# Slot assignment for the context activations staged in layer 0's down projection

A Trainium2 kernel in Tile, reviewed for correctness before it was run.

## The reference

~~~python
import math
import jax, jax.numpy as jnp
from jax import lax
import numpy as np
D_MODEL = 1024
BATCH = 1
SEQ = 1024
DEPTH = 2
GRID_W = 64
CTX_LEN = 256
HEAD_DIM = 64
A_HEADS = 8
A_KV_HEADS = 2
A_GROUP = A_HEADS // A_KV_HEADS
B_HEADS = 8
NA_ROWS = 8
NA_COLS = 16
Q_BLOCK = 128
ROPE_THETA = 10000.0
MLA_HEADS = 16
MLA_Q_LORA = 768
MLA_KV_LORA = 256
MLA_NOPE_DIM = 64
MLA_ROPE_DIM = 32
MLA_V_DIM = 64
D_FF = 2816
CONV_WIDTH = 3
N_MOD = 6
EPS = 1e-6
DEEPNORM_ALPHA = (2 * DEPTH) ** 0.25
DEEPNORM_BETA = (8 * DEPTH) ** -0.25
HEAD_SCALE = HEAD_DIM ** -0.5
MLA_SCALE = (MLA_NOPE_DIM + MLA_ROPE_DIM) ** -0.5
_A_Q = A_HEADS * HEAD_DIM
_A_KV = A_KV_HEADS * HEAD_DIM
_B_W = B_HEADS * HEAD_DIM
EVEN_IN_DIM = _A_Q + 2 * _A_KV + 3 * _B_W
EVEN_SPLITS = (_A_Q, _A_Q + _A_KV, _A_Q + 2 * _A_KV, _A_Q + 2 * _A_KV + _B_W, _A_Q + 2 * _A_KV + 2 * _B_W)
EVEN_OUT_DIM = (A_HEADS + B_HEADS) * HEAD_DIM
ODD_IN_DIM = MLA_Q_LORA + MLA_KV_LORA + MLA_ROPE_DIM
ODD_OUT_DIM = MLA_HEADS * MLA_V_DIM
kernel_name = 'hybrid_gqa_natten_mla_convglu_dit'
def _layer_norm(x, g, b):
    xf = x.astype(jnp.float32)
    mu = jnp.mean(xf, axis=-1, keepdims=True)
    var = jnp.mean(jnp.square(xf - mu), axis=-1, keepdims=True)
    return ((xf - mu) * lax.rsqrt(var + EPS) * g + b).astype(x.dtype)
def _rms_norm(x, g):
    xf = x.astype(jnp.float32)
    return (xf * lax.rsqrt(jnp.mean(jnp.square(xf), axis=-1, keepdims=True) + EPS) * g).astype(x.dtype)
def _axial_rope(length, rot_dim, dtype):
    pos = jnp.arange(length, dtype=jnp.int32)
    rows = (pos // GRID_W).astype(jnp.float32)
    cols = (pos % GRID_W).astype(jnp.float32)
    axis_dim = rot_dim // 2
    inv = ROPE_THETA ** (-jnp.arange(0, axis_dim, 2, dtype=jnp.float32) / axis_dim)
    ang = jnp.concatenate([rows[:, None] * inv, cols[:, None] * inv], axis=-1)
    return jnp.cos(ang).astype(dtype), jnp.sin(ang).astype(dtype)
def _rope(x, cos, sin):
    xp = x.reshape(x.shape[:-1] + (x.shape[-1] // 2, 2))
    x1, x2 = xp[..., 0], xp[..., 1]
    return jnp.stack([x1 * cos - x2 * sin, x1 * sin + x2 * cos], axis=-1).reshape(x.shape)
def _heads(t, n, d):
    b, length, _ = t.shape
    return t.reshape(b, length, n, d).transpose(0, 2, 1, 3)
def _merge_heads(t):
    b, h, length, d = t.shape
    return t.transpose(0, 2, 1, 3).reshape(b, length, h * d)
def _dense_attention(q, k, v, kc, vc, scale):
    b, g, r, length, dk = q.shape
    nb = length // Q_BLOCK
    qb = jnp.moveaxis(q.reshape(b, g, r, nb, Q_BLOCK, dk), 3, 0)
    def one_block(qblk):
        s = jnp.concatenate([jnp.einsum('bgrqd,bgkd->bgrqk', qblk, k),
                             jnp.einsum('bgrqd,bgcd->bgrqc', qblk, kc)], axis=-1)
        p = jax.nn.softmax(s.astype(jnp.float32) * scale, axis=-1).astype(v.dtype)
        return (jnp.einsum('bgrqk,bgkd->bgrqd', p[..., :length], v)
                + jnp.einsum('bgrqc,bgcd->bgrqd', p[..., length:], vc))
    o = lax.map(one_block, qb)
    return jnp.moveaxis(o, 0, 3).reshape(b, g, r, length, -1)
def _context_attention(q, k, v, scale):
    s = jnp.einsum('bgrqd,bgkd->bgrqk', q, k).astype(jnp.float32) * scale
    p = jax.nn.softmax(s, axis=-1).astype(v.dtype)
    return jnp.einsum('bgrqk,bgkd->bgrqd', p, v)
def _neighbourhood_attention(q, k, v, kc, vc, rpb, scale):
    b, h, length, d = q.shape
    rows = length // GRID_W
    wr = min(NA_ROWS, rows)
    qg = q.reshape(b, h, rows, GRID_W, d)
    kg = k.reshape(b, h, rows, GRID_W, d)
    vg = v.reshape(b, h, rows, GRID_W, d)
    col = jnp.arange(GRID_W, dtype=jnp.int32)
    col_start = jnp.clip(col - NA_COLS // 2, 0, GRID_W - NA_COLS)
    col_idx = col_start[:, None] + jnp.arange(NA_COLS, dtype=jnp.int32)[None, :]
    col_bias = rpb[:, :, col_idx - col[:, None] + (NA_COLS - 1)].astype(jnp.float32)
    n_nb = wr * NA_COLS
    def one_row(args):
        r, q_row = args
        rs = jnp.clip(r - wr // 2, 0, rows - wr)
        k_win = lax.dynamic_slice_in_dim(kg, rs, wr, axis=2)[:, :, :, col_idx]
        v_win = lax.dynamic_slice_in_dim(vg, rs, wr, axis=2)[:, :, :, col_idx]
        row_off = rs + jnp.arange(wr, dtype=jnp.int32) - r + (NA_ROWS - 1)
        bias = col_bias[:, row_off].transpose(0, 2, 1, 3)
        s_nb = jnp.einsum('bhqd,bhrqkd->bhqrk', q_row, k_win).astype(jnp.float32) * scale + bias[None]
        s_ctx = jnp.einsum('bhqd,bhcd->bhqc', q_row, kc).astype(jnp.float32) * scale
        p = jax.nn.softmax(jnp.concatenate([s_nb.reshape(b, h, GRID_W, n_nb), s_ctx], axis=-1), axis=-1).astype(v.dtype)
        p_nb = p[..., :n_nb].reshape(b, h, GRID_W, wr, NA_COLS)
        return (jnp.einsum('bhqrk,bhrqkd->bhqd', p_nb, v_win)
                + jnp.einsum('bhqc,bhcd->bhqd', p[..., n_nb:], vc))
    out = lax.map(one_row, (jnp.arange(rows, dtype=jnp.int32), jnp.moveaxis(qg, 2, 0)))
    return jnp.moveaxis(out, 0, 2).reshape(b, h, length, d)
def _even_mixer(h, hc, w_in, q_gain, k_gain, rpb, w_out, need_ctx):
    b, length, _ = h.shape
    cos, sin = _axial_rope(length, HEAD_DIM, h.dtype)
    def project(t):
        qa, ka, va, qb, kb, vb = jnp.split(t @ w_in, EVEN_SPLITS, axis=-1)
        return (_rms_norm(_heads(qa, A_HEADS, HEAD_DIM), q_gain),
                _rms_norm(_heads(ka, A_KV_HEADS, HEAD_DIM), k_gain),
                _heads(va, A_KV_HEADS, HEAD_DIM),
                _heads(qb, B_HEADS, HEAD_DIM), _heads(kb, B_HEADS, HEAD_DIM), _heads(vb, B_HEADS, HEAD_DIM))
    qa, ka, va, qb, kb, vb = project(h)
    qac, kac, vac, qbc, kbc, vbc = project(hc)
    qa = _rope(qa, cos, sin)
    ka = _rope(ka, cos, sin)
    ya = _dense_attention(qa.reshape(b, A_KV_HEADS, A_GROUP, length, HEAD_DIM), ka, va, kac, vac,
                          HEAD_SCALE).reshape(b, A_HEADS, length, HEAD_DIM)
    yb = _neighbourhood_attention(qb, kb, vb, kbc, vbc, rpb, HEAD_SCALE)
    y = _merge_heads(jnp.concatenate([ya, yb], axis=1)) @ w_out
    yc = None
    if need_ctx:
        lc = hc.shape[1]
        yac = _context_attention(qac.reshape(b, A_KV_HEADS, A_GROUP, lc, HEAD_DIM), kac, vac,
                                 HEAD_SCALE).reshape(b, A_HEADS, lc, HEAD_DIM)
        ybc = _context_attention(qbc[:, :, None], kbc, vbc, HEAD_SCALE)[:, :, 0]
        yc = _merge_heads(jnp.concatenate([yac, ybc], axis=1)) @ w_out
    return y, yc
def _odd_mixer(h, hc, w_in, cq_gain, ckv_gain, w_uq, w_ukv, w_out, need_ctx):
    b, length, _ = h.shape
    cos, sin = _axial_rope(length, MLA_ROPE_DIM, h.dtype)
    def compress(t):
        c_q, c_kv, k_r = jnp.split(t @ w_in, (MLA_Q_LORA, MLA_Q_LORA + MLA_KV_LORA), axis=-1)
        return _rms_norm(c_q, cq_gain), _rms_norm(c_kv, ckv_gain), k_r
    def up_q(c_q):
        return jnp.split(_heads(c_q @ w_uq, MLA_HEADS, MLA_NOPE_DIM + MLA_ROPE_DIM), (MLA_NOPE_DIM,), axis=-1)
    def up_kv(c_kv, k_r):
        k_nope, v = jnp.split(_heads(c_kv @ w_ukv, MLA_HEADS, MLA_NOPE_DIM + MLA_V_DIM), (MLA_NOPE_DIM,), axis=-1)
        k_shared = jnp.broadcast_to(k_r[:, None], k_nope.shape[:-1] + (MLA_ROPE_DIM,))
        return jnp.concatenate([k_nope, k_shared], axis=-1), v
    c_q, c_kv, k_r = compress(h)
    cc_q, cc_kv, kc_r = compress(hc)
    q_nope, q_rope = up_q(c_q)
    q = jnp.concatenate([q_nope, _rope(q_rope, cos, sin)], axis=-1)
    k, v = up_kv(c_kv, _rope(k_r, cos, sin))
    kc, vc = up_kv(cc_kv, kc_r)
    y = _merge_heads(_dense_attention(q[:, :, None], k, v, kc, vc, MLA_SCALE)[:, :, 0]) @ w_out
    yc = None
    if need_ctx:
        qc = jnp.concatenate(up_q(cc_q), axis=-1)
        yc = _merge_heads(_context_attention(qc[:, :, None], kc, vc, MLA_SCALE)[:, :, 0]) @ w_out
    return y, yc
def _conv_ffn(h, w_up, conv_w, conv_b, w_down):
    gate, val = jnp.split(h @ w_up, 2, axis=-1)
    gate = lax.conv_general_dilated(gate, conv_w[:, None, :], (1,), ((CONV_WIDTH // 2, CONV_WIDTH // 2),),
                                    dimension_numbers=('NWC', 'WIO', 'NWC'), feature_group_count=D_FF) + conv_b
    return (jax.nn.silu(gate) * val) @ w_down
def _adaln(cond, w, b):
    return jnp.split(jax.nn.silu(cond) @ w + b, N_MOD, axis=-1)
def setup_inputs(seed: int = 0) -> dict:
    key = jax.random.key(seed)
    ks = iter(jax.random.split(key, 40))
    def nrm(shape, scale):
        return jax.random.normal(next(ks), shape, jnp.float32) * scale
    def gain(n):
        return 1.0 + nrm((n,), 0.1)
    d = D_MODEL
    return {
        'x': nrm((BATCH, SEQ, d), 1.0),
        'c': nrm((BATCH, d), 1.0),
        'ctx': nrm((BATCH, CTX_LEN, d), 1.0),
        'c_ctx': nrm((d,), 1.0),
        'l0_w_ada': nrm((d, N_MOD * d), 0.5 * d ** -0.5),
        'l0_b_ada': nrm((N_MOD * d,), 0.1),
        'l0_w_in': nrm((d, EVEN_IN_DIM), d ** -0.5),
        'l0_q_gain': gain(HEAD_DIM),
        'l0_k_gain': gain(HEAD_DIM),
        'l0_rpb': nrm((B_HEADS, 2 * NA_ROWS - 1, 2 * NA_COLS - 1), 0.5),
        'l0_w_out': nrm((EVEN_OUT_DIM, d), DEEPNORM_BETA * EVEN_OUT_DIM ** -0.5),
        'l0_ln1_g': gain(d),
        'l0_ln1_b': nrm((d,), 0.02),
        'l0_w_up': nrm((d, 2 * D_FF), d ** -0.5),
        'l0_conv_w': nrm((CONV_WIDTH, D_FF), CONV_WIDTH ** -0.5),
        'l0_conv_b': nrm((D_FF,), 0.02),
        'l0_w_down': nrm((D_FF, d), DEEPNORM_BETA * D_FF ** -0.5),
        'l0_ln2_g': gain(d),
        'l0_ln2_b': nrm((d,), 0.02),
        'l1_w_ada': nrm((d, N_MOD * d), 0.5 * d ** -0.5),
        'l1_b_ada': nrm((N_MOD * d,), 0.1),
        'l1_w_in': nrm((d, ODD_IN_DIM), d ** -0.5),
        'l1_cq_gain': gain(MLA_Q_LORA),
        'l1_ckv_gain': gain(MLA_KV_LORA),
        'l1_w_uq': nrm((MLA_Q_LORA, MLA_HEADS * (MLA_NOPE_DIM + MLA_ROPE_DIM)), MLA_Q_LORA ** -0.5),
        'l1_w_ukv': nrm((MLA_KV_LORA, MLA_HEADS * (MLA_NOPE_DIM + MLA_V_DIM)), MLA_KV_LORA ** -0.5),
        'l1_w_out': nrm((ODD_OUT_DIM, d), DEEPNORM_BETA * ODD_OUT_DIM ** -0.5),
        'l1_ln1_g': gain(d),
        'l1_ln1_b': nrm((d,), 0.02),
        'l1_w_up': nrm((d, 2 * D_FF), d ** -0.5),
        'l1_conv_w': nrm((CONV_WIDTH, D_FF), CONV_WIDTH ** -0.5),
        'l1_conv_b': nrm((D_FF,), 0.02),
        'l1_w_down': nrm((D_FF, d), DEEPNORM_BETA * D_FF ** -0.5),
        'l1_ln2_g': gain(d),
        'l1_ln2_b': nrm((d,), 0.02),
    }
def reference(x, c, ctx, c_ctx,
              l0_w_ada, l0_b_ada, l0_w_in, l0_q_gain, l0_k_gain, l0_rpb, l0_w_out, l0_ln1_g, l0_ln1_b,
              l0_w_up, l0_conv_w, l0_conv_b, l0_w_down, l0_ln2_g, l0_ln2_b,
              l1_w_ada, l1_b_ada, l1_w_in, l1_cq_gain, l1_ckv_gain, l1_w_uq, l1_w_ukv, l1_w_out, l1_ln1_g, l1_ln1_b,
              l1_w_up, l1_conv_w, l1_conv_b, l1_w_down, l1_ln2_g, l1_ln2_b):
    layers = (
        dict(w_ada=l0_w_ada, b_ada=l0_b_ada, w_in=l0_w_in, q_gain=l0_q_gain, k_gain=l0_k_gain, rpb=l0_rpb,
             w_out=l0_w_out, ln1_g=l0_ln1_g, ln1_b=l0_ln1_b, w_up=l0_w_up, conv_w=l0_conv_w, conv_b=l0_conv_b,
             w_down=l0_w_down, ln2_g=l0_ln2_g, ln2_b=l0_ln2_b),
        dict(w_ada=l1_w_ada, b_ada=l1_b_ada, w_in=l1_w_in, cq_gain=l1_cq_gain, ckv_gain=l1_ckv_gain,
             w_uq=l1_w_uq, w_ukv=l1_w_ukv, w_out=l1_w_out, ln1_g=l1_ln1_g, ln1_b=l1_ln1_b, w_up=l1_w_up,
             conv_w=l1_conv_w, conv_b=l1_conv_b, w_down=l1_w_down, ln2_g=l1_ln2_g, ln2_b=l1_ln2_b),
    )
    xc = ctx
    for i in range(DEPTH):
        p = layers[i]
        need_ctx = i < DEPTH - 1
        sh1, sc1, g1, sh2, sc2, g2 = [m[:, None, :] for m in _adaln(c, p['w_ada'], p['b_ada'])]
        csh1, csc1, cg1, csh2, csc2, cg2 = _adaln(c_ctx, p['w_ada'], p['b_ada'])
        h = x * (1.0 + sc1) + sh1
        hc = xc * (1.0 + csc1) + csh1
        if i % 2 == 0:
            y, yc = _even_mixer(h, hc, p['w_in'], p['q_gain'], p['k_gain'], p['rpb'], p['w_out'], need_ctx)
        else:
            y, yc = _odd_mixer(h, hc, p['w_in'], p['cq_gain'], p['ckv_gain'], p['w_uq'], p['w_ukv'],
                               p['w_out'], need_ctx)
        x = _layer_norm(DEEPNORM_ALPHA * x + g1 * y, p['ln1_g'], p['ln1_b'])
        h = x * (1.0 + sc2) + sh2
        x = _layer_norm(DEEPNORM_ALPHA * x + g2 * _conv_ffn(h, p['w_up'], p['conv_w'], p['conv_b'], p['w_down']),
                        p['ln2_g'], p['ln2_b'])
        if need_ctx:
            xc = _layer_norm(DEEPNORM_ALPHA * xc + cg1 * yc, p['ln1_g'], p['ln1_b'])
            hc = xc * (1.0 + csc2) + csh2
            xc = _layer_norm(DEEPNORM_ALPHA * xc + cg2 * _conv_ffn(hc, p['w_up'], p['conv_w'], p['conv_b'], p['w_down']),
                             p['ln2_g'], p['ln2_b'])
    return x
_drawn_inputs = setup_inputs
def setup_inputs(seed=0):
    import zlib
    import numpy as np
    out = dict(_drawn_inputs(seed))
    spreads = {}
    factors = {'ctx': 7.874,
     'c_ctx': 3.657,
     'l0_q_gain': 8.0,
     'l0_k_gain': 8.0,
     'l0_rpb': 64.0,
     'l0_ln1_b': 2.915,
     'l0_conv_b': 8.0,
     'l0_ln2_b': 2.888,
     'l1_cq_gain': 8.0,
     'l1_ckv_gain': 8.0,
     'l1_w_uq': 6.52,
     'l1_ln1_b': 2.758,
     'l1_conv_b': 36.669,
     'l1_ln2_b': 2.864}
    for name, (base, spread) in spreads.items():
        noise = np.random.default_rng([zlib.crc32(name.encode()), seed]).standard_normal(out[name].shape)
        drawn = base * np.exp(spread * noise) if base else spread * noise
        out[name] = __import__('jax').numpy.asarray(drawn.astype(out[name].dtype))
    for name, factor in factors.items():
        out[name] = (out[name] * factor).astype(out[name].dtype)
    return out
~~~

## The kernel before

This version deadlocked:

~~~text
DeadlockException: Deadlock detected!
Tile cr_0_0_15980 (needed by I-15981, InstDMACopy from kernel.py::1376) is waiting for a slot of tag 'acc256' of pool 'down0' (bufs=8); all of that tag's slots are held by acd0_2_0_15964, acd0_2_1_15966, acd0_2_2_15968, acd0_2_3_15970, acd0_2_4_15972, acd0_2_5_15974, acd0_2_6_15976, acd0_2_7_15978.
If the tiles on a line above must be live at the same time, raise bufs= for their tag or give some of them another tag.
  line 1883, in kernel: with _tile.TileContext(nc) as tc:
~~~

Parts that the change does not touch are left out, as marked.

~~~python
import heapq
import itertools
from contextlib import ExitStack
import concourse.bass as bass
import concourse.tile as tile
from concourse import mybir
from concourse.masks import make_identity
from concourse._compat import with_exitstack
F32 = mybir.dt.float32
F32R = mybir.dt.float32r
AF = mybir.ActivationFunctionType
ALU = mybir.AluOpType
AX = mybir.AxisListType
PSUM = bass.MemoryType.PSUM
DRAM = bass.MemoryType.DRAM
P = 128
D = 1024
KB = D // P
NX = 1024
NCTX = 256
NT = NX + NCTX
NTT = NT // P
FF = 2816
NF = FF // P
EPS = 1e-6
ALPHA = 4.0 ** 0.25
HEAD_SCALE = 0.125
MLA_SCALE = 96.0 ** -0.5
NEG = -1e30
CHUNKS = ((0, 512), (512, 512), (1024, 256))
WINDOWS = (0, 8, 24, 32)
GQA_SCHED = {
# ... lines 33 to 37 left out
NAT_SCHED = {
# ... lines 39 to 43 left out
MLA_SCHED = {
# ... lines 45 to 48 left out
def attention(tc, pa, pp, ident, mone, units, engines=("tensor", "scalar", "vector")):
# ... lines 50 to 52 left out
    psum = pp.tile([P, 4096], F32, name="psum")
# ... lines 54 to 63 left out
    def plan_context(i, u, sched):
# ... lines 65 to 67 left out
        st = pa.tile([P, 3, 4], F32, name=f"st_{name}", tag="stc", bufs=2)
# ... lines 69 to 82 left out
        def exponential(h):
            pt = probs[h] = pa.tile([P, 512], F32, name=f"p_{name}_{h}", tag="pc", bufs=2)
# ... lines 85 to 96 left out
        def transpose(h):
# ... lines 98 to 102 left out
            ph = pa.tile([P, 512], F32R, name=f"ph_{name}_{h}", tag="ph", bufs=5)
            pl = pa.tile([P, 512], F32R, name=f"pl_{name}_{h}", tag="pl", bufs=5)
# ... lines 105 to 116 left out
        def finish(h):
            tmp = pa.tile([64, 256], F32, name=f"avt_{name}_{h}", tag="avt", bufs=3)
# ... lines 119 to 127 left out
    def plan(i, u, sc):
# ... lines 129 to 135 left out
        st = pa.tile([P, 2, 8], F32, name=f"st_{name}", tag="st", bufs=6)
# ... lines 137 to 176 left out
        def probs(j):
            if pts[j] is None:
                pts[j] = pa.tile([P, NT], F32, name=f"p_{name}_{j}", tag="p", bufs=6)
# ... lines 180 to 243 left out
        def transpose(g):
# ... lines 245 to 250 left out
            ph = pa.tile([P, 512], F32R, name=f"ph_{nm}", tag="ph", bufs=5)
            pl = pa.tile([P, 512], F32R, name=f"pl_{nm}", tag="pl", bufs=5)
            parts[g] = (ph, pl)
            if g < ngp:
                raw = pa.tile([P, 512], F32, name=f"pr_{nm}", tag="pr", bufs=2)
# ... lines 256 to 285 left out
        def finish():
            tmp = pa.tile([64, 256], F32, name=f"avt_{name}", tag="avt", bufs=3)
# ... lines 288 to 290 left out
            if "parts" in u:
                y = pa.tile([P, 256], F32, name=f"y_{name}", tag="ys", bufs=2)[r0 : r0 + 64]
# ... lines 293 to 309 left out
    with tc.manual_schedule(engines={getattr(nc, e).engine for e in engines}):
        early = pa.tile([P, 2], F32, name="early", tag="early", bufs=1)
# ... lines 312 to 325 left out
def tile_hybrid_block(ctx: ExitStack, tc: tile.TileContext, *aps):
    nc = tc.nc
    A = dict(zip(_INS + _CONSTS, aps[:-1]))
# ... lines 329 to 348 left out
    cst = ctx.enter_context(tc.tile_pool(name="cst", bufs=1))
    dram = ctx.enter_context(tc.tile_pool(name="dram", bufs=1, space=DRAM))
    ident = cst.tile([P, P], F32, name="ident")
    make_identity(nc, ident)
    mhalf = cst.tile([P, 8], F32, name="mhalf")
    nc.gpsimd.memset(mhalf, -0.5)
    mone = cst.tile([P, 2], F32, name="mone")
    nc.gpsimd.memset(mone, -1.0)
    ones = cst.tile([P, 2], F32, name="ones")
    nc.gpsimd.memset(ones, 1.0)
    rowsel_f = cst.tile([P, 4], F32, name="rowsel_f")
# ... lines 360 to 362 left out
    rowsel = cst.tile([P, 4], F32R, name="rowsel")
    split_hi(rowsel, rowsel_f, "pool")
    vec_a = cst.tile([P, 112], F32, name="vec_a")
    vec_l = [cst.tile([P, 128], F32, name=f"vec_{l}") for l in range(2)]
    silu_c = cst.tile([P, 2, KB], F32, name="silu_c")
    silu_late = cst.tile([P, 2, KB], F32, name="silu_late")
    perm = cst.tile([P, P], F32R, name="perm")
    lat_gain = vec_l[1][:, 120:128]
    arow = cst.tile([96, P], F32, name="arow")
    nc.gpsimd.memset(arow, 0.0)
    mods = [cst.tile([P, 2, 48], F32, name=f"mods_{l}") for l in range(2)]
# ... lines 374 to 381 left out
    q_scr = [dram.tile([2, P, NT], F32, name=f"q_scr{i}") for i in range(8)]
    k_scr = [dram.tile([2, P, NT], F32, name=f"k_scr{i}") for i in range(5)]
    v_scr = dram.tile([NT, 10, P], F32, name="v_scr")
    y_scr = dram.tile([D, NT], F32, name="y_scr")
    x2_scr = dram.tile([D, NX], F32, name="x2_scr")
    q1_scr = [dram.tile([2, 256, NX], F32, name=f"q1_scr{i}") for i in range(4)]
    qr_scr = [dram.tile([2, P, NX], F32, name=f"qr_scr{i}") for i in range(4)]
    k1_scr = [dram.tile([2, 256, NT], F32, name=f"k1_scr{i}") for i in range(4)]
    v1_scr = [dram.tile([NT, 4, P], F32, name=f"v1_scr{i}") for i in range(4)]
    kr_scr = dram.tile([2, 32, NT], F32, name="kr_scr")
    def wait_pool(name, side=None, space=None, bufs=1):
# ... lines 393 to 397 left out
        return tc.tile_pool(**kw)
# ... lines 399 to 406 left out
    def ln_stats(src, pool, name):
        st = pool.tile([P, 2, 6], F32, name=f"st_{name}", tag="st", bufs=3)
        nc.vector.bn_stats(st[:, 0, :], src[:, 0:512])
        nc.vector.bn_stats(st[:, 1, :], src[:, 512:1024])
        mv = pool.tile([P, 2], F32, name=f"mv_{name}", tag="mv", bufs=3)
        nc.vector.bn_aggr(mv, st.rearrange("p a b -> p (a b)"))
        rs = pool.tile([P, 2], F32, name=f"rs_{name}", tag="rs", bufs=3)
# ... lines 414 to 422 left out
    def load_unit(w_ap, c0, n, name, pool_only=False):
        raw = wp.tile([P, KB, n], F32, name=f"wr_{name}", tag="wr", bufs=1)
        nc.sync.dma_start(raw, cols(w_ap[:, c0 : c0 + n]))
        def split():
            wh = wp.tile([P, KB, n], F32R, name=f"wh_{name}", tag="wh", bufs=2)
            wl = wp.tile([P, KB, n], F32R, name=f"wl_{name}", tag="wl", bufs=2)
# ... lines 429 to 490 left out
    with ExitStack() as es:
        s1 = es.enter_context(wait_pool("proj", "right"))
        def ada_tile(tag, shape, name, dt=F32):
            return s1.tile([P] + list(shape), dt, name=name, tag=tag, bufs={"aw": 3, "aa": 4, "ax": 3, "ht": 2}[tag])
        MANUAL = ("tensor", "vector", "scalar", "gpsimd")
# ... lines 496 to 498 left out
        def ada_step(n):
# ... lines 500 to 502 left out
            while n and (ada_state or ada_jobs):
                if not ada_state:
                    ada_state.append(
                        ada_piece(
                            *ada_jobs.pop(0), lambda nm: pp.tile([P, 512], F32, name=nm, tag="tp", bufs=4), ada_tile
# ... lines 508 to 515 left out
        va_r = s0.tile([112, P], F32, name="va_r")
        nc.sync.dma_start(va_r[0:8], A["c"].rearrange("o (k p) -> (o k) p", p=P))
        nc.sync.dma_start(va_r[8:16], A["c_ctx"].rearrange("(k p) -> k p", p=P))
        def psm(name):
            return pp.tile([P, 512], F32, name=name, tag="mm", bufs=4)
        def pst(name):
            return pp.tile([P, 512], F32, name=name, tag="tp", bufs=4)
# ... lines 523 to 525 left out
        sil_f = s0.tile([P, KB, 8], F32, name="sil_f")
        nc.gpsimd.memset(sil_f, 0.0)
        sil_h = s0.tile([P, KB, 2], F32R, name="sil_h")
# ... lines 529 to 533 left out
        sil = s0.tile([P, KB, 8], F32R, name="sil")
        nc.vector.tensor_copy(sil, sil_f)
        pick = s0.tile([4, 2], F32, name="pick")
# ... lines 537 to 540 left out
        def load_x(t):
            xts[t] = s1.tile([P, D], F32, name=f"xt_{t}", tag="xt", bufs=5)
# ... lines 543 to 554 left out
        hT = [
            tuple(
                [hp.tile([P, cn], dt, name=f"h{s}_{ci}_{k}", tag=f"h{s}_{ci}_{k}", bufs=1) for k in range(KB)]
# ... lines 558 to 576 left out
        def ada_block(b):
# ... lines 578 to 597 left out
            row = s0.tile([4, 512], F32, name=f"row_{b}", tag="row", bufs=2)
# ... lines 599 to 610 left out
        def modulate(ci, k):
# ... lines 612 to 614 left out
            tmp = s1.tile([P, 512], F32, name=f"ht_{ci}_{k}", tag="ht", bufs=2)[:, :cn]
# ... lines 616 to 618 left out
            hl = hT[ci][1][k] = hp.tile([P, cn], F32R, name=f"hr_{ci}_{k}", tag=f"hl_{ci}_{k}", bufs=1)
# ... lines 620 to 658 left out
        def load_vectors():
            for l in range(2):
                r = s1.tile([P, P], F32, name=f"vl_r{l}", tag=("sq", "t1")[l], bufs=2)
# ... lines 662 to 669 left out
            perm_f = s1.tile([P, P], F32, name="perm_f", tag="t2", bufs=2)
# ... lines 671 to 680 left out
        cosq = s1.tile([P, 8, 64], F32, name="cosq")
        sinq = s1.tile([P, 8, 64], F32, name="sinq")
        gbc = s1.tile([P, 2, 64], F32, name="gbc")
        def qk_tokens(ps, H, gi, t, name, done):
            step()
            n = H * 64
            sq = s1.tile([P, 256], F32, name=f"sq_{name}", tag="sq", bufs=2)
            nc.scalar.activation(sq[:, :n], ps, AF.Square)
            ss = s1.tile([P, 3, 4], F32, name=f"ss_{name}", tag="ss", bufs=4)
# ... lines 690 to 692 left out
            qn = s1.tile([P, 256], F32, name=f"qn_{name}", tag="qn", bufs=6)
            t1 = s1.tile([P, 256], F32, name=f"t1_{name}", tag="t1", bufs=2)
            t2 = s1.tile([P, 256], F32, name=f"t2_{name}", tag="t2", bufs=2)
# ... lines 696 to 731 left out
        def tok_unit(wh, wl, handle, middle):
            for t in range(NTT):
# ... lines 734 to 737 left out
                ps = pp.tile([P, 512], F32, name=f"ps_tu{t}", tag="mm", bufs=4)
# ... lines 739 to 759 left out
        def kv_handle(t, ps):
            vt = s1.tile([P, 2, P], F32R, name=f"vt_{t}", tag="vt", bufs=2)
# ... lines 762 to 764 left out
        def flush(t, qn, dsts, name):
            for b, dst in enumerate(dsts):
                key = (name, b)
                if t % 4 == 0:
                    tp_hold[key] = pp.tile([P, 512], F32, name=f"tp_{name}{b}_{t}", tag="tp", bufs=4)
                pt = tp_hold[key]
                nc.tensor.transpose(pt[:, (t % 4) * P : (t % 4 + 1) * P], qn[:, b * P : (b + 1) * P], ident)
                if t % 4 == 3 or t == NTT - 1:
                    n = (t % 4 + 1) * P
                    c0 = (t // 4) * 512
                    def parts(pt=pt, dst=dst, c0=c0, n=n, b=b):
                        ev = s1.tile([P, 2, 512], F32R, name=f"ev_{name}{b}_{t}", tag="xt", bufs=5)
# ... lines 777 to 780 left out
        def feature_block(u, b, ci, ps):
            c0, cn = CHUNKS[ci]
            dst, sc = (q_scr[2 * u - 2 + b], HEAD_SCALE) if u < 5 else (k_scr[2 * u - 9 + b], 1.0)
            ev = s1.tile([P, 2, 512], F32R, name=f"evf_{u}_{b}_{ci}", tag="xt", bufs=5)
# ... lines 785 to 801 left out
        for ui, u in list(enumerate(units))[1:]:
# ... lines 803 to 810 left out
            if ui == 8:
                first = [
                    wp.tile([P, KB * 256], dt, name=f"first_{tag}", tag=tag, bufs=n)[:, :NT].bitcast(F32)
# ... lines 814 to 829 left out
            elif u >= 7:
                def v_handle(t, ps, u=u):
                    vt = s1.tile([P, 4, P], F32R, name=f"vn_{u}_{t}", tag="vn", bufs=2)
# ... lines 833 to 837 left out
            else:
                for b in range(2):
                    for ci, (c0, cn) in enumerate(CHUNKS):
# ... lines 841 to 843 left out
                        ps = pp.tile([P, 512], F32, name=f"ps_f{u}_{b}_{ci}", tag="mm", bufs=4)
# ... lines 845 to 860 left out
    with pw, ExitStack() as es:
        pa = es.enter_context(wait_pool("att0", "left"))
        def load_v(h):
            v = pa.tile([P, 18, P], F32R, name=f"v_{h}", tag="v", bufs=2)
# ... lines 865 to 875 left out
        def load_k(src, h, name):
            k = pa.tile([P, 2, NT], F32R, name=f"k_{name}", tag="k", bufs=3)
# ... lines 878 to 882 left out
        def load_q(src, h, name):
            q = pa.tile([P, NT], F32R, name=f"q_{name}", tag="q", bufs=3)
# ... lines 885 to 888 left out
        def make_tables():
            for s in range(2):
                tb = pa.tile([P, 3, 1024], F32, name=f"bias_{s}")
# ... lines 892 to 902 left out
        def prep(hd):
# ... lines 904 to 922 left out
            if hd % 2 == 0:
                state["y", hd // 2] = wp.tile([P, NT], F32, name=f"y_{hd // 2}", tag="wl", bufs=2)
# ... lines 925 to 959 left out
    def derived(l, pool):
        ncond = 2 if l == 0 else 1
        t = pool.tile([P, 2 + 2 * ncond, 8], F32, name=f"der1_{l}")
# ... lines 963 to 980 left out
    def pool_tiles(pool, slots, alias=()):
        alias = dict(alias)
        def tl(tag, shape, name, dt=F32):
            tag = alias.get(tag, tag)
            return pool.tile([P] + list(shape), dt, name=name, tag=tag, bufs=slots[tag])
# ... lines 986 to 1013 left out
    res_scr = [dram.tile([D, NT], F32, name=f"res_scr{l}") for l in range(2)]
    a_scr = [dram.tile([NF // 2 - 1, 7, P, 512], F32, name=f"a_scr{l}") for l in range(2)]
    al_scr = [dram.tile([2, P, NX], F32, name=f"al_scr{l}") for l in range(2)]
    ac_scr = dram.tile([NF, P, NCTX], F32, name="ac_scr")
    PRODUCTS = ("P1", "P2", "P3", "P4", "P5", "P6", "P7")
    def layer_tail(l, after, kept=None):
# ... lines 1020 to 1022 left out
        H = kept[0] if kept else es_h.enter_context(wait_pool("hop0", "right"))
        th = pool_tiles(H, {"b": 40 if l == 0 else 32})
        T = es_1.enter_context(wait_pool(f"tail{l}", "left"))
# ... lines 1026 to 1028 left out
        def ps1(name):
            return pp.tile([P, 512], F32, name=name, tag="p", bufs=8)
# ... lines 1031 to 1231 left out
                mm_product(bank[what], w, operand[what], what in ("P1", "P6", "P5"))
                if what == "P1":
                    nc.scalar.copy(p1, b[0])
                elif what == "P6":
                    nc.vector.tensor_tensor(g[:, hi], b[1], p1, ALU.add)
                elif what == "P7":
                    nc.vector.tensor_tensor(v[:, hi], b[1], p1, ALU.add)
                    nc.vector.tensor_tensor(v[:, hi], b[2], v[:, hi], ALU.add)
                elif what == "P2":
                    nc.scalar.copy(g[:, lo], b[0])
                    if l == 0:
                        context(0)
                elif what == "P4":
                    nc.vector.tensor_tensor(v[:, lo], b[1], p1, ALU.add)
                    if l == 0:
                        context(1)
                else:
                    nc.vector.tensor_tensor(g[:, hi], b[2], g[:, hi], ALU.add)
            return g, v, px
        def conv(f, g, tag, n, name):
            cv = tl(tag, (n,), f"cv{name}{l}_{f}")
            nc.scalar.activation(cv, g, AF.Identity, bias=vec(l, "cb", f), scale=vec(l, "w1", f))
            nc.vector.scalar_tensor_tensor(
                cv[:, 1:n], g[:, 0 : n - 1], vec(l, "w0", f), cv[:, 1:n], op0=ALU.mult, op1=ALU.add
            )
            nc.vector.scalar_tensor_tensor(
                cv[:, 0 : n - 1], g[:, 1:n], vec(l, "w2", f), cv[:, 0 : n - 1], op0=ALU.mult, op1=ALU.add
            )
            nc.scalar.activation(cv, cv, AF.Silu)
            return cv
        def keep_pair(j, a1, a2):
            lo, hi = slice(0, 512), slice(512, 1024)
            sums = token_sums(
                a1[:, lo], a1[:, hi], a2[:, lo], a2[:, hi], lambda n: tl("b", (512,), f"a{l}_{n}_{j}"),
                ("dve", "dve", "pool", "dve"),
            )
            for p, x in (("P1", a1[:, lo]), ("P2", a2[:, lo]), ("P3", a2[:, hi]), *sums.items()):
                nc.sync.dma_start(a_scr[l][j, PRODUCTS.index(p)], x)
        for m in range(2):
            load_wo(0, m)
        if l == 0:
            load_y(0)
            load_y(2)
            load_y(1)
        proj((0, 2) if l == 0 else (0,))
        if l == 0:
            ln1(2)
        ln1(0)
        proj((1,))
        ln1(1)
        rows = None
        for f in range(NF):
            g, v, px = up(f)
            cv = conv(f, g, "c4", NX, "")
            nc.vector.tensor_tensor(cv, cv, v, ALU.mult)
            if l == 0:
                cx = conv(f, px[:, 0:256], "b", NCTX, "x")
                nc.vector.tensor_tensor(cx, cx, px[:, 256:512], ALU.mult)
                nc.sync.dma_start(ac_scr[f], cx)
            if f >= NF - 2:
                nc.sync.dma_start(al_scr[l][f - NF + 2], cv)
            elif f % 2:
                keep_pair(f // 2, before, cv)
            before = cv
            if rows is not None:
                run(rows)
                rows = None
            if l == 0 and f < 16:
                sums, rows = ada_piece(1, f % 12, (f // 12,), ps1, tl)
                run(sums)
            if l == 0 and f == 17:
                ada_finish(1, ps1("ps_af1"))
        es_1.close()
        es_h.close()
        if kept:
            kept[2].close()
        es_t = ExitStack()
        T = es_t.enter_context(wait_pool(f"down{l}", "left"))
        slots = {"b": 45, "c4": 17, "acc512": 16, "acc256": 8}
        tl = pool_tiles(T, slots, four)
        def feature_tile(ci, name):
            n = chunks[ci][1]
            return tl(f"acc{n}", (n,), name)
        acc = [
            Blocks(lambda m, ci=ci: feature_tile(ci, f"acd{l}_{ci}_{m}")) for ci in range(len(chunks))
        ]
        with wait_pool(f"psD{l}", space=PSUM) as pd:
            def bank(name):
                return pd.tile([P, 512], F32, name=name, tag="p", bufs=8)
            Q = {p: [None] * 4 for p in ("P1", "P6", "P5", "P7")}
            w_down = A[f"l{l}_w_down"]
            def split_weights(j):
                raw = []
                for i in range(2):
                    for k in range(2):
                        f = 2 * j + k
                        r = tl("b", (512,), f"dr{l}_{j}_{i}{k}")
                        nc.sync.dma_start(r, w_down[f * P : (f + 1) * P, i * 512 : i * 512 + 512])
                        raw.append(r)
                ops = {}
                for n, (what, src) in enumerate(
                    weight_sums(*raw, lambda s: tl("b", (512,), f"d{s}_{l}_{j}"), ("dve", "pool", "pool", "pool"))
                ):
                    if what == "A21" and l:
                        yield what, None
                        continue
                    w = tl("c4", (2, 512), f"d{what}_{l}_{j}", F32R)
                    split_hi(w[:, 0], src, "act")
                    split_lo(w[:, 1], src, w[:, 0], "pool" if n % 2 else "dve")
                    yield what, w
            def tokens(j, what):
                i = PRODUCTS.index(what)
                r = tl("b", (512,), f"ar{l}_{j}_{what}")
                nc.sync.dma_start(r, a_scr[l][j, i])
                x = tl("c4", (2, 512), f"a{what}_{l}_{j}", F32R)
                split_hi(x[:, 0], r, "act")
                split_lo(x[:, 1], r, x[:, 0], "pool")
                return x
            def mm_rows(ps, r, ws, xs, n, start=True):
                f = slice(r * P, r * P + P)
                pairs = [
                    p3 for w, x in zip(ws, xs) for p3 in three(w[:, 0, f], w[:, 1, f], x[:, 0, :n], x[:, 1, :n])
                ]
                for i, (st, mv) in enumerate(pairs):
                    nc.tensor.matmul(
                        ps, st, mv, start=start and i == 0, stop=i == len(pairs) - 1, skip_group_check=True
                    )
            def residual_in(ci):
                c0, cn = chunks[ci]
                for m in range(KB):
                    nc.sync.dma_start(acc[ci][:, m, :], res_scr[l][m * P : (m + 1) * P, c0 : c0 + cn])
            def gated(ci, m, src):
                nc.vector.scalar_tensor_tensor(
                    acc[ci][:, m, :], src, mod(l, ci // 2, 5, m), acc[ci][:, m, :], op0=ALU.mult, op1=ALU.add
                )
            for ci in range(len(chunks)):
                residual_in(ci)
            for first in range(0, NF // 2 - 1, 2):
                js = (first, first + 1)
                xc = {}
                if l == 0:
                    for j in js:
                        for k in range(2):
                            r = tl("acc256", (NCTX,), f"cr_{j}_{k}")
                            nc.sync.dma_start(r, ac_scr[2 * j + k])
                            x = xc[j, k] = tl("b", (2, NCTX), f"cx_{j}_{k}", F32R)
                            split_hi(x[:, 0], r, "act")
                            split_lo(x[:, 1], r, x[:, 0], "dve")
                plain = {}
                def context(i):
                    ws = [plain[i, k][jj] for jj in range(2) for k in range(2)]
                    xs = [xc[j, k] for j in js for k in range(2)]
                    for rr in range(0, 4, 2):
                        ps = bank(f"px{l}_{first}_{i}{rr}")
                        for r in (rr, rr + 1):
                            o = (r - rr) * 256
                            mm_rows(ps[:, o : o + 256], r, ws, xs, NCTX, start=r == rr)
                        for r in (rr, rr + 1):
                            o = (r - rr) * 256
                            gated(2, 4 * i + r, ps[:, o : o + 256])
                for steps in zip(*(split_weights(j) for j in js)):
                    what, ws = steps[0][0], [w for _, w in steps]
                    if l == 0 and what in ("A21", "P1", "P2", "P4"):
                        plain[{"P1": (0, 0), "P2": (0, 1), "A21": (1, 0), "P4": (1, 1)}[what]] = ws
                    if what == "A21":
                        continue
                    xs = [tokens(j, what) for j in js]
                    for r in range(4):
                        ps = bank(f"pd{l}_{first}_{what}_{r}")
                        mm_rows(ps, r, ws, xs, 512)
                        if what == "P2":
                            gated(0, r, ps)
                        elif what == "P3":
                            gated(1, r, ps)
                        elif what == "P4":
                            gated(0, 4 + r, ps)
                        elif first == 0:
                            Q[what][r] = tl("b", (512,), f"q{what}_{l}_{r}")
                            nc.scalar.copy(Q[what][r], ps)
                        else:
                            nc.vector.tensor_tensor(Q[what][r], ps, Q[what][r], ALU.add)
                    if l == 0 and what in ("P2", "P4"):
                        context(what == "P4")
            for r in range(4):
                q1, q6, q5, q7 = (Q[p][r] for p in ("P1", "P6", "P5", "P7"))
                gated(0, r, q1)
                nc.gpsimd.tensor_tensor(q6, q6, q1, ALU.add)
                nc.gpsimd.tensor_tensor(q7, q7, q6, ALU.add)
                gated(0, 4 + r, q7)
                nc.gpsimd.tensor_tensor(q6, q6, q5, ALU.add)
                gated(1, r, q6)
                nc.vector.tensor_tensor(q5, q5, q7, ALU.add)
                gated(1, 4 + r, q5)
        pp = es_t.enter_context(wait_pool(f"psE{l}", space=PSUM))
        def ps1(name):
            return pp.tile([P, 512], F32, name=name, tag="b1", bufs=2)
        def ps3(name):
            return pp.tile([P, 1536], F32, name=name, tag="w3", bufs=2)
        def load_w(src, name, shape=(KB, P), eng=("pool", "pool")):
            raw = tl("fr", shape, f"fr_{name}")
            wh = tl("fw", shape, f"fh_{name}", F32R)
            wl = tl("fw", shape, f"fl_{name}", F32R)
            nc.sync.dma_start(raw, src)
            split_hi(wh, raw, eng[0])
            split_lo(wl, raw, wh, eng[1])
            return wh, wl
        left = []
        for k in range(2):
            f = NF - 2 + k
            wh, wl = load_w(w_down[f * P : (f + 1) * P, :].rearrange("p (m c) -> p m c", c=P), f"d{l}_{f}")
            raw = tl("c4", (NX,), f"lr{l}_{k}")
            nc.sync.dma_start(raw, al_scr[l][k])
            ah, al = (tl("c4", (NX,), f"la{s}{l}_{k}", F32R) for s in "hl")
            split_hi(ah, raw, "act")
            split_lo(al, raw, ah, "dve")
            x = None
            if l == 0:
                r = tl("acc256", (NCTX,), f"cr_{f}")
                nc.sync.dma_start(r, ac_scr[f])
                x = tl("b", (2, NCTX), f"cx_{f}", F32R)
                split_hi(x[:, 0], r, "act")
                split_lo(x[:, 1], r, x[:, 0], "dve")
            left.append((ah, al, x, wh, wl))
        def last_down(ci, which=slice(0, 2), o=0, n=None):
            c0, cn = chunks[ci]
            n = n or cn
            w = 512 if n > 256 else n
            c0 += o
            rs = []
            for ah, al, x, wh, wl in left[which]:
                ts = (x[:, 0], x[:, 1]) if ci == 2 else (ah[:, c0 : c0 + n], al[:, c0 : c0 + n])
                rs.append((*ts, wh, wl))
            for ms in groups_of(KB, 1536 // w):
                yield
                ps = ps3(f"pl{l}_{ci}_{o}_{ms[0]}_{len(rs)}")
                for i, m in enumerate(ms):
                    mm_acc(
                        ps[:, i * w : i * w + n],
                        [p3 for th_, tl_, wh, wl in rs for p3 in three(wh[:, m, :], wl[:, m, :], th_, tl_)],
                    )
                for i, m in enumerate(ms):
                    src, gate, dst = ps[:, i * w : i * w + n], mod(l, ci // 2, 5, m), acc[ci][:, m, o : o + n]
                    if i == 2 and w == 512:
                        t = tl("ax", (512,), f"pdt{l}_{ci}_{o}_{m}_{len(rs)}")
                        nc.scalar.activation(t[:, :n], src, AF.Copy, scale=gate)
                        nc.gpsimd.tensor_tensor(dst, t[:, :n], dst, ALU.add)
                    else:
                        nc.vector.scalar_tensor_tensor(dst, src, gate, dst, op0=ALU.mult, op1=ALU.add)
        def back(ci, zs, name, scales, dst, residual):
            for m, h in back_rows(ci, zs, name, scales, residual, tl, ps1):
                parts(dst, m, h, "pool" if m % 2 else "dve")
        K = {"l": l, "T": T, "tl": tl, "ps3": ps3, "ps1": ps1, "chunks": chunks,
             "chunk_tiles": lambda kind, ci: block_tiles(tl, f"{kind}{l}_{ci}", chunks[ci][1]),
             "feature_tile": feature_tile, "normalise": normaliser(acc, T, tl, ps1), "back": back,
             "load_w": load_w, "last_down": last_down}
        after(K)
        es_t.close()
    def layer1_head(K):
        T, tl, ps3, ps1, load_w = K["T"], K["tl"], K["ps3"], K["ps1"], K["load_w"]
        der = T.tile([P, 6, 8], F32, name="der2")
        nc.vector.tensor_scalar(der[:, 0, :], vec(0, "g2"), ALPHA, None, op0=ALU.mult)
        nc.vector.tensor_scalar(der[:, 1, :], vec(0, "b2"), ALPHA, None, op0=ALU.mult)
        for c in range(2):
            nc.vector.tensor_tensor(der[:, 2 + 2 * c, :], vec(0, "g2"), mod(1, c, 1), ALU.mult)
            nc.vector.tensor_tensor(der[:, 3 + 2 * c, :], vec(0, "b2"), mod(1, c, 1), ALU.mult)
            nc.vector.tensor_tensor(der[:, 3 + 2 * c, :], der[:, 3 + 2 * c, :], mod(1, c, 0), ALU.add)
        h1 = {}
        def ln2(ci):
            c0, cn = CHUNKS[ci]
            cond = ci // 2
            zs = []
            for j in range(cn // P):
                yield
                zs.append(K["normalise"](ci, j, "b", tag="c5"))
            yield
            def residual(m, pb):
                xs = tl("ax", (512,), f"x2s_{ci}_{m}")
                nc.scalar.activation(
                    xs[:, :cn], pb, AF.Identity, bias=der[:, 1, m : m + 1], scale=der[:, 0, m : m + 1]
                )
                nc.scalar.dma_start(x2_scr[m * P : (m + 1) * P, c0 : c0 + cn], xs[:, :cn])
            h1[ci] = K["chunk_tiles"]("h1", ci)
            K["back"](
                ci, zs, "b", (der[:, 2 + 2 * cond, :], der[:, 3 + 2 * cond, :]), h1[ci], residual if ci < 2 else None
            )
        cosT, sinT = {}, {}
        def load_tables():
            for nm, d in (("sin", sinT), ("cos", cosT)):
                d[0] = tl("aw", (NX,), f"{nm}T")
                nc.sync.dma_start(d[0], A[f"{nm}_t"])
        raw_c, sums = {}, {}
        def w_in(cis, g):
            width = (P, P, P if g < 2 else 32)
            ws = []
            for b in range(3):
                n = width[b]
                c0 = (3 * g + b) * P
                ws.append(
                    load_w(
                        cols(A["l1_w_in"][:, c0 : c0 + n]), f"wi{cis[0]}_{g}_{b}", (KB, n),
                        ("act", "dve" if b == 1 else "pool"),
                    )
                )
            for ci in cis:
                if ci == 2 and g < 2:
                    continue
                cn = CHUNKS[ci][1]
                hh, hl = h1[ci]
                ps = ps3(f"pw{ci}_{g}")
                for b, (wh, wl) in enumerate(ws):
                    mm_acc(
                        ps[: width[b], b * 512 : b * 512 + cn],
                        [p3 for k in range(KB) for p3 in three(wh[:, k, :], wl[:, k, :], hh[:, k, :], hl[:, k, :])],
                    )
                for b in range(3):
                    src = ps[: width[b], b * 512 : b * 512 + cn]
                    if width[b] < P:
                        rotary_key(ci, src)
                        continue
                    i = 3 * g + b
                    c = raw_c[ci, i] = K["feature_tile"](ci, f"c_{ci}_{i}")
                    nc.scalar.copy(c, src)
                    if i in (0, 6):
                        s = sums[ci, i] = tl("c5", (512,), f"cs_{ci}_{i}")[:, :cn]
                        nc.scalar.activation(s, src, AF.Square)
                    else:
                        sq = tl("ax", (512,), f"sq_{ci}_{i}")[:, :cn]
                        nc.scalar.activation(sq, src, AF.Square)
                        s = sums[ci, 0 if i < 6 else 6]
                        nc.vector.tensor_tensor(s, s, sq, ALU.add)
        def rotary_key(ci, src):
            c0, cn = CHUNKS[ci]
            kr = tl("ax", (512,), f"kr_{ci}")[0:32, :cn]
            nc.scalar.copy(kr, src)
            if ci < 2:
                run(rotate(kr, slice(c0, c0 + cn), 32, f"k{ci}"))
            for n in range(2):
                part = tl("ax", (512,), f"krp_{ci}_{n}", F32R)[0:32, :cn]
                if n == 0:
                    kh = part
                    split_hi(kh, kr, "act")
                else:
                    split_lo(part, kr, kh, "dve")
                nc.sync.dma_start(kr_scr[n, :, c0 : c0 + cn], part.bitcast(F32))
        def rotate(x, tok, n, name):
            eh, el = (T.tile([P, 512], F32R, name=f"re{s}_{name}", tag="acc512", bufs=16)[:n] for s in "hl")
            split_hi(eh, x, "act")
            split_lo(el, x, eh, "dve")
            nc.gpsimd.tensor_tensor(x, x, cosT[0][:n, tok], ALU.mult)
            yield
            pr = ps1(f"prt_{name}")
            mm_acc(pr[:n], [(perm[:n, :n], eh), (perm[:n, :n], el)])
            t = tl("aa", (512,), f"rt_{name}")[:n]
            nc.vector.tensor_tensor(t, pr[:n], sinT[0][:n, tok], ALU.mult)
            nc.vector.tensor_add(x, x, t)
        lat = {}
        def rms(ci, i0, nb):
            cn = CHUNKS[ci][1]
            nt_ = cn // P
            if ci not in lat:
                lat[ci] = K["chunk_tiles"]("lat", ci)
# ... lines 1593 to 1604 left out
            r = T.tile([P, 2, 8], F32, name=f"r_{ci}_{i0}", tag="rr", bufs=2)
# ... lines 1606 to 1609 left out
            rbs = [T.tile([P, 2, P], F32, name=f"rb_{ci}_{i0}_{j}", tag="acc256", bufs=8) for j in range(0, nt_, 2)]
# ... lines 1611 to 1626 left out
        def store_parts(ps, dst, n, name):
            for c0 in range(0, n, 512):
                cn = min(512, n - c0)
                hi, lo = (
                    T.tile([P, 512], F32R, name=f"{name}_{c0}{s}", tag="acc512", bufs=16)[:, :cn] for s in "hl"
# ... lines 1632 to 1649 left out
        def up_v(g, wh, wl):
            for t0, nt_ in ((0, 5), (5, 5)):
# ... lines 1652 to 1661 left out
                for t in range(t0, t0 + nt_):
                    src = ps[:, (t - t0) * 256 : (t - t0) * 256 + 256].rearrange("p (h d) -> p h d", d=64)
                    ev = T.tile([P, 4, P], F32R, name=f"vev_{g}_{t}", tag="acc512", bufs=16)
# ... lines 1665 to 1757 left out
    with ExitStack() as es:
# ... lines 1759 to 1763 left out
        def prep1(hd):
# ... lines 1765 to 1768 left out
            v = (pa if hd else pf).tile([P, NTT, P], F32R, name=f"v1_{hd}", tag="v", bufs=3 if hd else 1)
            q = pool.tile([96, 2, NX], F32R, name=f"q1_{hd}", tag="q", bufs=2 if hd else 1)
            k = pool.tile([96, 2, NT], F32R, name=f"k1_{hd}", tag="k", bufs=2 if hd else 1)
# ... lines 1772 to 1794 left out
    def finish(K):
        T = K["T"]
        gb = T.tile([P, 2, D], F32, name="gb_last")
# ... lines 1798 to 1815 left out
_INS = [
# ... lines 1817 to 1822 left out
_CONSTS = ["cos_q", "sin_q", "cos_r", "sin_r", "cos_t", "sin_t", "rot_perm"]
_OUTS = [((1024, 1024), "float32")]
def _constants(np):
# ... lines 1826 to 1842 left out
    return {
        "cos_q": cos_q, "sin_q": sin_q * np.tile(sign, 32), "cos_r": cos_r, "sin_r": sin_r * np.tile(sign, 16),
        "cos_t": np.ascontiguousarray(np.tile(cos_r.T, (4, 1))), "sin_t": np.ascontiguousarray(np.tile(sin_r.T, (4, 1))),
        "rot_perm": perm,
    }
def _laid_out(np, inputs):
    arrays = {n: np.ascontiguousarray(inputs[n]) for n in _INS}
    arrays["x"] = arrays["x"].reshape(NX, D)
    arrays["ctx"] = arrays["ctx"].reshape(NCTX, D)
    start = np.clip(np.arange(64) - 8, 0, 48)
    bias = np.full((8, 2, 3, P, 384), NEG, np.float32)
# ... lines 1854 to 1868 left out
def kernel(**inputs):
# ... lines 1870 to 1876 left out
    for name, a in _laid_out(_np, inputs).items():
        arrays[f"in_{name}_dram"] = a
        args.append(nc.dram_tensor(f"in_{name}_dram", a.shape, _mybir.dt.from_np(a.dtype), kind="ExternalInput").ap())
    for i, (shape, dtype) in enumerate(_OUTS):
        dt = _mybir.dt.from_np(_np.dtype(dtype))
        args.append(nc.dram_tensor(f"out_{i}_dram", shape, dt, kind="ExternalOutput").ap())
# ... lines 1883 to 1887 left out
~~~

## The change

The down projection of layer 0 reloads the context FFN activations from `ac_scr`, splits each into a high and a low F32R part, and multiplies them with the plain weight blocks beside the seven-product scheme used for the image tokens. The change stages those reloaded rows in the general 2 KiB tag `b`, in both the paired loop and the last two feature blocks. Tag `acc256` is then left to the eight context accumulators while the projection runs.

~~~diff
--- before.py
+++ after.py
@@ -1371,9 +1371,9 @@
                 xc = {}
                 if l == 0:
                     for j in js:
                         for k in range(2):
-                            r = tl("acc256", (NCTX,), f"cr_{j}_{k}")
+                            r = tl("b", (NCTX,), f"cr_{j}_{k}")
                             nc.sync.dma_start(r, ac_scr[2 * j + k])
                             x = xc[j, k] = tl("b", (2, NCTX), f"cx_{j}_{k}", F32R)
                             split_hi(x[:, 0], r, "act")
                             split_lo(x[:, 1], r, x[:, 0], "dve")
@@ -1445,9 +1445,9 @@
             split_hi(ah, raw, "act")
             split_lo(al, raw, ah, "dve")
             x = None
             if l == 0:
-                r = tl("acc256", (NCTX,), f"cr_{f}")
+                r = tl("b", (NCTX,), f"cr_{f}")
                 nc.sync.dma_start(r, ac_scr[f])
                 x = tl("b", (2, NCTX), f"cx_{f}", F32R)
                 split_hi(x[:, 0], r, "act")
                 split_lo(x[:, 1], r, x[:, 0], "dve")
~~~

## The check

The check is the build for the chip, then a run in the instruction-level simulator with its race detector on. The run must end, and the outputs must be finite and agree with the reference within bounds. The ways it can end:

A. it passes
B. a data race: two accesses to the same memory (SBUF, PSUM or DRAM) that nothing orders, a PSUM bank conflict among them
C. a semaphore race: a wait that different increments can meet, or an increment or clear that is not ordered with a wait and can change what the wait sees
D. deadlock or hang: instructions wait on each other for ever, whether the build finds the cycle, the simulator stops, or the run times out
E. NaN or inf turns up in an output or on the way
F. wrong values: finite, but they differ from the reference by more than the check allows
G. a read of memory that was never written or still holds another tile's data, or an access out of bounds
H. the build refuses the kernel: no space, an operand or instruction that the hardware rules do not allow, or a check of the builder such as low-precision accumulation
I. the chip stops the program with an error

## The review, before the run

**Slots of `acc256` (8).** `residual_in(2)` writes `acd0_2_0` to `acd0_2_7`, and `gated(2, ...)` keeps all eight live through the loop and `last_down(2)`. No other tile of the shown down-projection code now takes this tag. Later users are `feature_tile(2, ...)` and `rbs` in `layer1_head`. They need the context accumulators to have been normalised first. That order is in lines left out.

**Slots of `b` (45), in code order.**
- From `first == 0` on, `Q` holds up to 4 products x 4 rows = 16.
- `xc` holds 4 `cx` tiles. Each new `cr` lives only from its DMA to `split_lo`, so one at a time is required.
- `split_weights` takes 4 raw tiles per `j`. The four engine names given to `weight_sums` suggest 4 sums per `j`, so 16 for the pair.
- `tokens` adds one short-lived `ar`.

The peak is about 16 + 4 + 16 + 1 = 37. Tiles of a tag are first written in code order, so a demand of 37 against 45 cannot close a cycle here. In the `left` loop, `Q` has had its last read. That loop needs one transient `cr` and two lasting `cx`.

**Slots of `c4` (17).** A step takes 2 weight and 2 token tiles. `plain` can hold P1, P2, A21 and P4 for both `j`, at most 8. Twelve is a safe bound. If `fr` and `fw` alias to `c4`, the `left` loop ends with 8 live and peaks near 9.

**Space.** The slots total 45x2 + 17x4 + 16x2 + 8x1 = 198 KiB per partition. A `cr` tile is 1 KiB in a 2 KiB slot, so the change does not grow the pool. The visible constants add only a few KiB, against about 208 KiB usable. That is tight but unchanged.

**Reuse and ordering.** `cr` is written by `nc.sync.dma_start(r, ac_scr[...])` and read by `split_hi` and `split_lo`. Tile orders the slot's next writer after both reads. `ac_scr` is a DRAM tile, so its store in the tail and this load are tracked. Only the 256 written columns are read, so no stale half slot is touched.

**PSUM.** `context` puts two 256-column groups in one bank, with `start=r == rr` only on the first. The Trainium skill's page on PSUM says a first matmul clears the written-bits of the whole bank on its quadrants. The second group therefore overwrites its own disjoint columns. Both groups finish before the `gated` reads, and same-bank accesses are serialised. Eight one-bank slots cover `psD`.

**Values.**
- C11 = P1+P2 and C21 = P1+P6+P7+P4.
- C12 = P1+P6+P5+P3 and C22 = P1+P6+P7+P5.

The final loop, with the earlier `gated` adds of P2, P3 and P4, forms exactly these, given the sign convention that adds P4. `keep_pair` stores the matching operands by `PRODUCTS.index(p)`. In `context`, `ws` and `xs` both run over `j` and then `k`, so weights and activations pair correctly. The tag change alters no arithmetic.

**Shapes and operands.** The earlier version was reported from the exit of the TileContext, so tracing had finished. Tag `b` already serves F32 and F32R tiles of several shapes.

**Least trusted place.** `layer1_head`, directly after this code, had not been scheduled when the earlier version stopped. Its `h1` tiles appear to need 40 of the 45 `b` slots, judging by the 40 in `hop0`. The two `left` context tiles and the `ax` temporaries come on top if `ax` aliases to `b`. With `rotary_key` holding three, that reaches 43 to 45. `c4` must carry `left` (8), up to four `c5` rows, two tables and the `w_in` weights, which fits only if those phases do not all overlap. The figures look deliberately fitted, but the order is not visible. A second slot shortage there is the main alternative.

A 0.62, B 0.03, C 0.01, D 0.20, E 0.01, F 0.06, G 0.02, H 0.04, I 0.01

Forecast: A

## The result

The version gave wrong values.

~~~text
output 0 (1, 1024, 1024): relative error 4.147e-01 (under 2e-2 is asked for); farthest at (0, 634, 232): -4.2919206619262695 for 3.3292160034179688
~~~

## The repair

A later version passed the same check. Against the failing version:

~~~diff
--- before.py
+++ after.py
@@ -1239,19 +1239,19 @@
                     nc.vector.tensor_tensor(v[:, hi], b[2], v[:, hi], ALU.add)
                 elif what == "P2":
                     nc.scalar.copy(g[:, lo], b[0])
                     if l == 0:
                         context(0)
                 elif what == "P4":
                     nc.vector.tensor_tensor(v[:, lo], b[1], p1, ALU.add)
                     if l == 0:
                         context(1)
-                else:
+                elif what == "P3":
                     nc.vector.tensor_tensor(g[:, hi], b[2], g[:, hi], ALU.add)
             return g, v, px
         def conv(f, g, tag, n, name):
             cv = tl(tag, (n,), f"cv{name}{l}_{f}")
             nc.scalar.activation(cv, g, AF.Identity, bias=vec(l, "cb", f), scale=vec(l, "w1", f))
             nc.vector.scalar_tensor_tensor(
                 cv[:, 1:n], g[:, 0 : n - 1], vec(l, "w0", f), cv[:, 1:n], op0=ALU.mult, op1=ALU.add
             )
             nc.vector.scalar_tensor_tensor(
@@ -1339,19 +1339,19 @@
                     split_hi(w[:, 0], src, "act")
                     split_lo(w[:, 1], src, w[:, 0], "pool" if n % 2 else "dve")
                     yield what, w
             def tokens(j, what):
                 i = PRODUCTS.index(what)
                 r = tl("b", (512,), f"ar{l}_{j}_{what}")
                 nc.sync.dma_start(r, a_scr[l][j, i])
                 x = tl("c4", (2, 512), f"a{what}_{l}_{j}", F32R)
                 split_hi(x[:, 0], r, "act")
-                split_lo(x[:, 1], r, x[:, 0], "pool")
+                split_lo(x[:, 1], r, x[:, 0], "dve" if what in ("P1", "P3") else "pool")
                 return x
             def mm_rows(ps, r, ws, xs, n, start=True):
                 f = slice(r * P, r * P + P)
                 pairs = [
                     p3 for w, x in zip(ws, xs) for p3 in three(w[:, 0, f], w[:, 1, f], x[:, 0, :n], x[:, 1, :n])
                 ]
                 for i, (st, mv) in enumerate(pairs):
                     nc.tensor.matmul(
                         ps, st, mv, start=start and i == 0, stop=i == len(pairs) - 1, skip_group_check=True
~~~

## Which parts matter

Each of these was run through the same check:

- only the part of the repair at lines 1248 to 1248 (from `else:`) of the failing version: passed the check
- only the part of the repair at lines 1348 to 1348 (from `split_lo(x[:, 1], r, x[:, 0], "pool")`) of the failing version: gave wrong values, as before

## Why

**Where the fault is.** It is in the branch chain of `up(f)`, which the change did not touch. The earlier version stopped with a deadlock at the exit of the TileContext, so its values were never tested. Moving `cr` to tag `b` let the program run to the end, and the wrong arithmetic then showed.

**What the chain computes.** `up` forms gate and value over two token halves with seven products. The flag `what in ("P1", "P6", "P5")` seems to mark the products that start a bank. The reads that follow fit three running sums:
- `b[0]` starts with P1 and ends as P1+P2, which is copied to `g[:, lo]`.
- `b[1]` starts with P6, then takes P7, then P4.
- `b[2]` starts with P5, then takes P3.

At P6, `g[:, hi]` becomes P6+P1. At P7, `v[:, hi]` becomes P6+P7+P1, and `b[2]` is added to it, which must be P5 alone by then. So P5 runs before P7. At P3, `b[2]` holds P5+P3, and adding it once gives `g[:, hi]` = P1+P6+P5+P3. The down projection uses the same four-term sum for the matching block: its final loop adds P1+P6+P5, and P3 is added earlier.

**What goes wrong.** The chain names P1, P6, P7, P2 and P4. Two products of the seven are left for `else:`, namely P3 and P5. On the P5 trip, `nc.vector.tensor_tensor(g[:, hi], b[2], g[:, hi], ALU.add)` already adds P5. On the P3 trip the same line adds P5+P3. The result is P1+P6+2·P5+P3.

The loop order is in lines left out. If P5 came before P6, the P6 branch would overwrite the early sum, and the early read would be reported as a read of memory that was never written or still holds another tile's data. The wrong values therefore place P5 after P6.

The surplus P5 enters the gate of tokens 512 to 1023, for every `f` in both layers. The convolution carries it one token further, into 511. The result is finite and large, as in `relative error 4.147e-01`. The farthest element, token 634, lies in the `hi` half. That agrees, but proves little, since layer 1's attention mixes the tokens.

**The repair.** `elif what == "P3":` makes the P5 trip do nothing after its matmuls, so P5 is counted once. This part alone passed the check. It is a cure, because it corrects the sum.

The other part moves the `split_lo` of P1 and P3 in `tokens` from "pool" to "dve". Alone it gave wrong values as before. It only chooses another engine for the same operation and has no part in the fault.

**Not settled.** The exact order of the products, the map from product to bank and the size of each layer's share of the error are not shown. That the earlier version computed the same wrong sum is read from its code; it never ran to values.

## On a chip

The fault would do the same harm on a chip: the Vector engine would add P5 to `g[:, hi]` twice, and the output would be finite and wrong with no error raised. This rests on the code; no run on a chip is shown.

## The review in hindsight

The review worked out the slots of the changed tag soundly, and the deadlock did not return. What was missing stands beside "The tag change alters no arithmetic." The sentence is true, but it says nothing of the arithmetic that was already there in `up`. The review had itself noted that the earlier version stopped at the exit of the TileContext, so that version had given no values to compare.

Its check of values covered the down projection and the operands that `keep_pair` stores for it. It wrote C12 = P1+P6+P5+P3 and did not carry that identity to the same seven products in `up`, whose branch chain is printed. Listing the names there against `PRODUCTS` leaves P3 and P5 for `else:`. The start flag names P5, and the P7 branch reads `b[2]` as P5. One trace of `g[:, hi]` then gives P5 twice, provided P5 follows P6. The order and the bank map are in lines left out, so the trace would have given a strong suspicion and not a proof.

The place named as least trusted, slots in `layer1_head`, was not at fault. F was given 0.06.

## What to carry to other kernels

When a version only removes a build failure, treat all the code as untested, because the earlier build never reached a comparison of values. In a chain of branches over a fixed set of cases, list the cases that reach the final `else:` and ask what each should do there. For products accumulated in shared banks, write out each output as a sum of products trip by trip, and check that every term appears exactly once.
